# A change to a kernel

A Trainium2 kernel in raw Bass. Each change is traced through the code before it is run; then its result is given, and at the end why.

## The inputs

From the reference program:

~~~python
D_MODEL = 1024
BATCH = 1
SEQ = 1024
DEPTH = 1
ATT_HEADS = 8
ATT_HEAD_DIM = 64
ATT_WIDTH = ATT_HEADS * ATT_HEAD_DIM
Q_BLOCK = 128
CONV_WIDTH = 512
CONV_TAPS = 31
SC_WIDTH = 512
SC_TAPS = 3
N_BRANCH = 3
_IN_SIZES = (ATT_WIDTH, ATT_WIDTH, ATT_WIDTH, ATT_HEADS,
             CONV_WIDTH, CONV_WIDTH, SC_WIDTH, SC_WIDTH, SC_WIDTH)
IN_COLS = sum(_IN_SIZES)
IN_SPLITS = [sum(_IN_SIZES[:i + 1]) for i in range(len(_IN_SIZES) - 1)]
N_EXPERTS = 32
N_GROUPS = 8
EXPERTS_PER_GROUP = N_EXPERTS // N_GROUPS
TOP_K = 2
EXPERT_FF = 512
DISPATCH_BLOCK = 256
DEEPNORM_ALPHA = (2 * DEPTH) ** 0.25
DEEPNORM_BETA = (8 * DEPTH) ** -0.25
LN_EPS = 1e-5
kernel_name = "fox_conformer_shortconv_grouped_moe_deepnorm"
_drawn_inputs = setup_inputs
def setup_inputs(seed: int = 0) -> dict:
    key = jax.random.key(seed)
    ks = jax.random.split(key, 24)
    f32 = jnp.float32
    L, D = DEPTH, D_MODEL
    nrm = lambda k, shape: jax.random.normal(k, shape, f32)
    x = nrm(ks[0], (BATCH, SEQ, D))
    w_in = nrm(ks[1], (L, D, IN_COLS)) * D ** -0.5
    b_forget = 3.0 + 0.1 * nrm(ks[2], (L, ATT_HEADS))
    conv_w = nrm(ks[3], (L, CONV_TAPS, CONV_WIDTH)) * CONV_TAPS ** -0.5
    conv_b = 0.02 * nrm(ks[4], (L, CONV_WIDTH))
    conv_ln_g = 1.0 + 0.02 * nrm(ks[5], (L, CONV_WIDTH))
    conv_ln_b = 0.02 * nrm(ks[6], (L, CONV_WIDTH))
    sc_w = nrm(ks[7], (L, SC_TAPS, SC_WIDTH)) * SC_TAPS ** -0.5
    w_branch = nrm(ks[8], (L, N_BRANCH, ATT_WIDTH, D)) * (ATT_WIDTH ** -0.5 * DEEPNORM_BETA)
    w_gate = nrm(ks[9], (L, N_BRANCH, D, D)) * D ** -0.5
    b_gate = 0.02 * nrm(ks[10], (L, N_BRANCH, D))
    w_out = nrm(ks[11], (L, D, D)) * (D ** -0.5 * DEEPNORM_BETA)
    ln1_g = 1.0 + 0.02 * nrm(ks[12], (L, D))
    ln1_b = 0.02 * nrm(ks[13], (L, D))
    w_up = nrm(ks[14], (L, N_EXPERTS, D, 2 * EXPERT_FF)) * D ** -0.5
    w_down = nrm(ks[15], (L, N_EXPERTS, EXPERT_FF, D)) * (EXPERT_FF ** -0.5 * DEEPNORM_BETA)
    ln2_g = 1.0 + 0.02 * nrm(ks[16], (L, D))
    ln2_b = 0.02 * nrm(ks[17], (L, D))
    w_router = nrm(ks[18], (D, N_EXPERTS)) * D ** -0.5
    b_router = 0.01 * nrm(ks[19], (N_EXPERTS,))
    return {"x": x, "w_in": w_in, "b_forget": b_forget, "conv_w": conv_w,
            "conv_b": conv_b, "conv_ln_g": conv_ln_g, "conv_ln_b": conv_ln_b,
            "sc_w": sc_w, "w_branch": w_branch, "w_gate": w_gate, "b_gate": b_gate,
            "w_out": w_out, "ln1_g": ln1_g, "ln1_b": ln1_b, "w_up": w_up,
            "w_down": w_down, "ln2_g": ln2_g, "ln2_b": ln2_b,
            "w_router": w_router, "b_router": b_router}
def setup_inputs(seed=0):
    import zlib
    import numpy as np
    out = dict(_drawn_inputs(seed))
    spreads = {}
    factors = {'b_forget': 34.808,
     'conv_b': 3.859,
     'conv_ln_g': 4.329,
     'conv_ln_b': 7.729,
     'b_gate': 5.446,
     'ln2_g': 8.203,
     'ln2_b': 8.23}
    for name, (base, spread) in spreads.items():
        noise = np.random.default_rng([zlib.crc32(name.encode()), seed]).standard_normal(out[name].shape)
        drawn = base * np.exp(spread * noise) if base else spread * noise
        out[name] = __import__('jax').numpy.asarray(drawn.astype(out[name].dtype))
    for name, factor in factors.items():
        out[name] = (out[name] * factor).astype(out[name].dtype)
    return out
~~~

## The kernel

This version passes the check below. Parts that the changes do not touch are left out, as marked.

~~~python
import numpy as np
import concourse.bass as bass
from concourse import mybir
from contextlib import ExitStack
FP32 = mybir.dt.float32
FP32R = mybir.dt.float32r
BF16 = mybir.dt.bfloat16
I32 = mybir.dt.int32
ALU = mybir.AluOpType
ACT = mybir.ActivationFunctionType
AX = mybir.AxisListType
P = 128
SEQ = 1024
D = 1024
KT = D // P
TT = SEQ // P
HALF = 512
HEADS, DH = 8, 64
W = 512
CT = W // P
CTAPS, STAPS = 31, 3
NBR = 3
Q0, K0, V0, F0 = 0, W, 2 * W, 3 * W
A0 = F0 + HEADS
G0, B0, C0, H0 = A0 + W, A0 + 2 * W, A0 + 3 * W, A0 + 4 * W
KC = 4
RING = 4
ROW_CONVW = 0
ROW_SCW = CTAPS
ROW_CONVB = ROW_SCW + STAPS
ROW_LNG = ROW_CONVB + 1
ROW_LNB = ROW_LNG + 1
ROW_BGATE = ROW_LNB + 1
ROWS = ROW_BGATE + NBR * D // W
NE, NG, EPG, TOPK = 32, 8, 4, 2
FF = 512
NBLK = NE + (SEQ * TOPK) // P
NB1 = NBLK + 1
NO_TOK = 4 * SEQ
# ... lines 40 to 46 stand in the diff
STATIC = NE - 1
O_PIECE = 8
ALPHA = 2.0 ** 0.25
EPS = 1e-5
MASKED = -1e30
KB = 1024
PASSES = 3
CONV_LINKS = CTAPS + STAPS
LN_D = 5
KINDS = ("g", "a", "c", "h", "b", "q", "k", "v")
COL = dict(g=G0, a=A0, c=C0, h=H0, b=B0, q=Q0, k=K0, v=V0)
NCH = 2 * len(KINDS)
CB = CT * NCH
GT = 2 * KT
CC = CB + 2 * GT
STEPS = HEADS * TT
ORDER = (7, 0, 6, 1, 5, 2, 4, 3)
PAIRED = {2: 0, 3: 1, 6: 2, 7: 3}
AUG = DH + 4
STREAM = [("g", 0, 0), ("g", 0, 1), ("g", 1, 0), ("g", 1, 1), ("b", 0, 0)]
for _i in range(2, KT):
    STREAM += [("g", _i, 0), ("g", _i, 1), ("b", _i - 1, 0)]
STREAM += [("b", _t, 0) for _t in range(KT - 1, NBR * KT)]
CE = CC + len(STREAM)
POS = {_w: CC + _p for _p, _w in enumerate(STREAM)}
def program(nc, x, w_in, b_forget, conv_w, conv_b, conv_ln_g, conv_ln_b, sc_w,
            w_branch, w_gate, b_gate, w_out, ln1_g, ln1_b, w_up, w_down,
            ln2_g, ln2_b, w_router, b_router, out):
    ctx = ExitStack()
    base = (nc.sbuf_base + 127) // 128 * 128
    def at(name, shape, dtype, kb):
        return nc.alloc_sbuf_tensor_at(name, shape, dtype, offset=base + int(kb * KB))
    def sem(name):
        return ctx.enter_context(nc.semaphore(name))
    with ctx:
        ctx.enter_context(nc.sbuf_tensor("whole_map", [P, 207 * KB // 4], FP32))
        xt_hi = at("xt_hi", [P, KT, SEQ], FP32R, 0)
        xt_lo = at("xt_lo", [P, KT, SEQ], FP32R, 32)
        x_raw = at("x_raw", [P, TT, D], FP32, 64)
        qkv = at("qkv", [P, 3 * CT, SEQ], FP32, 64)
        conv = at("conv", [P, CT, SEQ], FP32, 112)
        sc1 = at("sc1", [P, SEQ], FP32, 128)
        q_raw = at("q_raw", [P, SEQ], FP32, 132)
        k_raw = at("k_raw", [P, SEQ], FP32, 136)
        vt_raw = at("vt_raw", [P, SEQ], FP32, 140)
        wf_raw = at("wf_raw", [P, KT, HEADS], FP32, 132)
        wf_hi = at("wf_hi", [P, KT, HEADS], FP32R, 132.5)
        wf_lo = at("wf_lo", [P, KT, HEADS], FP32R, 133)
        w_raw = at("w_raw", [P, RING, KC, P], FP32, 144)
        w_hi = at("w_hi", [P, RING, KC, P], FP32R, 152)
        w_lo = at("w_lo", [P, RING, KC, P], FP32R, 160)
        upad = at("upad", [P, CTAPS - 1 + SEQ], FP32, 168)
        sg = at("sg", [P, SEQ], FP32, 173)
        hpad = at("hpad", [P, STAPS - 1 + SEQ], FP32, 177)
        cbuf = at("cbuf", [P, SEQ], FP32, 182)
        scacc = at("scacc", [P, SEQ], FP32, 182)
        rows = at("rows", [ROWS, W], FP32, 186)
        fz = at("fz", [HEADS, SEQ], FP32, 188)
        fe = at("fe", [HEADS, SEQ], FP32, 192)
        fc = at("fc", [HEADS, SEQ], FP32, 196)
        f_hi = at("f_hi", [HEADS, SEQ], FP32R, 188)
        f_lo = at("f_lo", [HEADS, SEQ], FP32R, 200)
        o_att = at("o_att", [P, CT, SEQ], FP32, 64)
        gate_t = at("gate_t", [P, 2, SEQ], FP32, 80)
        q_dup = [at("q_dup0", [P, SEQ], FP32R, 188), at("q_dup1", [P, SEQ], FP32R, 88)]
        k_two = [at("k_two0", [P, SEQ], FP32R, 192), at("k_two1", [P, SEQ], FP32R, 92)]
        q_low = [at("q_low0", [AUG, SEQ], FP32R, 196), at("q_low1", [AUG, SEQ], FP32R, 96)]
        k_aug = [at("k_aug0", [AUG, SEQ], FP32R, 200), at("k_aug1", [AUG, SEQ], FP32R, 100)]
        v_two = at("v_two", [P, TT, 4, DH], FP32R, 104)
        pt_hi = [at("pt_hi0", [P, TT, 2 * P], FP32R, 112), at("pt_hi1", [P, KC, 2 * P], FP32R, 177)]
        pt_lo = [at("pt_lo0", [P, TT, 2 * P], FP32R, 120), at("pt_lo1", [P, KC, 2 * P], FP32R, 181)]
        prob = [at("prob0", [P, SEQ], FP32, 173), at("prob1", [P, HALF], FP32, 128)]
        o_half = at("o_half", [P, 2, 2 * P], FP32, 130)
        ident = at("ident", [P, P], FP32, 204)
        ident_b = at("ident_b", [P, P], BF16, 204.5)
        mask_b = at("mask_b", [P, 2 * P], BF16, 204.75)
        cols = at("cols", [P, ROWS, CT], FP32, 205.25)
        bf = at("bf", [HEADS, 1], FP32, 206)
        stat = at("stat", [P, 2, 16], FP32, 206.125)
        eps = at("eps", [P, 1], FP32, 206.0625)
# ... lines 127 to 176 left out
        e_of = at("e_of", [P, GRP, NG, EPG], FP32, 206.625)
        e4 = at("e4", [P, GRP, EPG], FP32, 206.875)
        rank4 = at("rank4", [P, GRP, EPG], FP32, 206.90625)
        oh4 = at("oh4", [P, TOPK, GRP, EPG], FP32, 206.9375)
        v4 = at("v4", [P, TOPK, GRP, EPG], FP32, 205.75)
        v_k = at("v_k", [P, TOPK, GRP], FP32, 205.8125)
        tab_a = at("tab_a", [P, 2, NE], FP32, 72)
        ev = at("ev", [P, 4, NE], FP32, 140)
        bmap = at("bmap", [P, NBLK - NE, NE], FP32, 140.75)
        oh_base = at("oh_base", [P, TOPK, TT, NE], FP32, 140.75)
        by_rank_o = at("by_rank_o", [P, 2, P], FP32, 140.75)
        cnt_i = at("cnt_i", [P, NE], I32, 143.25)
        rk_i = at("rk_i", [P, TOPK, TT], I32, 143.375)
        ovb = at("ovb", [P, TOPK, TT], FP32, 143.4375)
        rmod = at("rmod", [P, TOPK, TT], FP32, 143.5)
        blk_o = at("blk_o", [P, TOPK, TT], FP32, 143.5625)
        of_blk = at("of_blk", [P, NBLK - NE], FP32, 143.625)
        vals_o = at("vals_o", [P, 2, 2, NOV], FP32, 142)
        expert_i = at("expert_i", [P, NBLK], I32, 203)
        last_i = at("last_i", [P, 1], I32, 203.1875)
        tail_i = at("tail_i", [P, 1], I32, 203.9375)
        turn_i = at("turn_i", [P, 1], I32, 203.96875)
        tok_tab = at("tok_tab", [P, NB1], I32, 203.21875)
        gate_tab = at("gate_tab", [P, NB1], FP32, 203.65625)
        tok_i = at("tok_i", [P, 1], I32, 203.875)
        row_i = at("row_i", [P, 1], I32, 203.90625)
        e_hi = at("e_hi", [P, RSPL, D], FP32R, 0)
        e_lo = at("e_lo", [P, RSPL, D], FP32R, 24)
        xg = at("xg", [P, D], FP32, 48)
        xe_hi = at("xe_hi", [P, KT, P], FP32R, 52)
        xe_lo = at("xe_lo", [P, KT, P], FP32R, 56)
        ht_hi = at("ht_hi", [P, DNT, P], FP32R, 60)
        ht_lo = at("ht_lo", [P, DNT, P], FP32R, 62)
        ye = at("ye", [P, D], FP32, 76)
        sil = at("sil", [P, FF], FP32, 112)
        hid = at("hid", [P, FF], FP32, 114)
        e_raw = [at(f"e_raw{i}", [P, 2, D], FP32, kb) for i, kb in enumerate(RING_KB)]
        x1_scaled = at("x1_scaled", [P, D], FP32, 76)
        zin = at("zin", [P, TT, D], FP32, 80)
        zout = at("zout", [P, 4, D], FP32, 144)
        zsq = at("zsq", [P, D], FP32, 160)
        zst = at("zst", [P, TT, 16], FP32, 164)
        lng2 = at("lng2", [P, D], FP32, 124)
        lnb2 = at("lnb2", [P, D], FP32, 128)
        ps = ctx.enter_context(nc.psum_tensor("ps", [P, 8, HALF], FP32))
        forget_d = nc.dram_tensor("forget_d", [HEADS, 2, 4, SEQ], FP32, kind="Internal").ap()
        qkv_d = nc.dram_tensor("qkv_d", [3, W, SEQ], FP32, kind="Internal").ap()
        gates_d = nc.dram_tensor("gates_d", [GT, P, SEQ], FP32, kind="Internal").ap()
        conv_d = nc.dram_tensor("conv_d", [W, SEQ], FP32, kind="Internal").ap()
        sc_d = nc.dram_tensor("sc_d", [W, SEQ], FP32, kind="Internal").ap()
        x1_d = nc.dram_tensor("x1_d", [SEQ, D], FP32, kind="Internal").ap()
        z_d = nc.dram_tensor("z_d", [SEQ, D], FP32, kind="Internal").ap()
        rows_in, wf_in, forget_out = sem("rows_in"), sem("wf_in"), sem("forget_out")
        consts, pads, xt_t, xt_h, xt_l = sem("consts"), sem("pads"), sem("xt_t"), sem("xt_h"), sem("xt_l")
        cols_t, cols_ok, wf_h, wf_l, f_mm, f_act, f_dve = (sem(n) for n in (
            "cols_t", "cols_ok", "wf_h", "wf_l", "f_mm", "f_act", "f_dve"))
        raw_in = [sem(f"raw_in{i}") for i in range(RING)]
        hi_ok = sem("hi_ok")
        lo_ok = sem("lo_ok")
        w_used = sem("w_used")
        evac = [sem("evac0"), sem("evac1")]
        conv_chain = sem("conv_chain")
        sc_out, conv_out, conv_in, sc_in = sem("sc_out"), sem("conv_out"), sem("conv_in"), sem("sc_in")
        first_out, qkv_out = sem("first_out"), sem("qkv_out")
        qk_in, v_in, aug_in = sem("qk_in"), sem("v_in"), [sem("aug_in0"), sem("aug_in1")]
        qk_h, qk_l = sem("qk_h"), sem("qk_l")
        v_t, v_h, v_l = sem("v_t"), sem("v_h"), sem("v_l")
        s_ok, max_ok, exp_ok, inv_ok, norm_ok = sem("s_ok"), sem("max_ok"), sem("exp_ok"), sem("inv_ok"), sem("norm_ok")
        t_ok, pt_h, pt_l, o_ok, o_up, o_sum, p_zero = sem("t_ok"), sem("pt_h"), sem("pt_l"), sem("o_ok"), sem("o_up"), sem("o_sum"), sem("p_zero")
        g_mm, tanh_ok, gate_out, gate_in = sem("g_mm"), sem("tanh_ok"), [sem("gate_out0"), sem("gate_out1")], [sem("gate_in0"), sem("gate_in1")]
        ln_t, ln_copy, ln_stats, ln_dve, ln_t2, ln_act = (sem(n) for n in ("ln_t", "ln_copy", "ln_stats", "ln_dve", "ln_t2", "ln_act"))
        br_h, br_l, gate_ok, merge_ok, merge_chain = sem("br_h"), sem("br_l"), sem("gate_ok"), sem("merge_ok"), sem("merge_chain")
        wo_in = [sem(f"wo_in{i}") for i in range(3)]
        wo_h, wo_l, par6_in, xres_in = sem("wo_h"), sem("wo_l"), sem("par6_in"), [sem("xres_in0"), sem("xres_in1")]
        ms_h, ms_l, y_mm, y1_ok, ln6, x1_ok, x1_out = (sem(n) for n in (
            "ms_h", "ms_l", "y_mm", "y1_ok", "ln6", "x1_ok", "x1_out"))
        rt_t1, rt_c, rt_mm, r_max = (sem(n) for n in ("rt_t1", "rt_c", "rt_mm", "r_max"))
        r_const, r_chain, r_exp, r_sel, r_cnt, r_vals, r_tab, r_done = (sem(n) for n in (
            "r_const", "r_chain", "r_exp", "r_sel", "r_cnt", "r_vals", "r_tab", "r_done"))
        o_vals, o_tab, tab_copy = sem("o_vals"), sem("o_tab"), sem("tab_copy")
# ... lines 257 to 262 stand in the diff
        th_ok, ht_h, ht_l, ye_ok, ye_out = sem("th_ok"), sem("ht_h"), sem("ht_l"), sem("ye_ok"), sem("ye_out")
        par9_in, x1s_ok, z_init = sem("par9_in"), sem("x1s_ok"), sem("z_init")
        z_sum, z_mean, z_var, ln9 = sem("z_sum"), sem("z_mean"), sem("z_var"), sem("ln9")
        out_ok, out_dma = sem("out_ok"), [sem(f"out_dma{u}") for u in range(4)]
        std3, std6, std9 = sem("std3"), sem("std6"), sem("std9")
        passed = sem("passed")
        block = ctx.enter_context(nc.Block())
        def flat(b, n=2):
            return ps[:, b:b + n, :].rearrange("p a b -> p (a b)")
        def tiles(b, n=2):
            return ps[:, b:b + n, :].rearrange("p a (k n) -> p (a k) n", n=P)
        def item(b, s):
            return XT * b - DNT + s
        def raw_slot(b, s):
            return item(b, s) // 2 % RRAW if isinstance(b, int) else item(STATIC, s) // 2 % RRAW
        def raw_count(b, s):
            if isinstance(b, int) and b <= STATIC:
                return item(b, s) // 2 // RRAW + 1
            return b - RTURN
        RTURN = STATIC - raw_count(STATIC, 0)
        for _s in range(XT):
            assert raw_count(STATIC, _s) == STATIC - RTURN
        def ntiles(r):
            return r + 1
        def x_bank(t):
            return (0, 2, 4, 6, 2, 4, 6, 2)[t]
        def s_bank(n):
            return flat(0) if n % 2 == 0 else ps[:, 2, :]
        def o_bank(j):
            return ps[:, 3, 0:2 * P]
        def b_bank(t):
            return 0 if t < KT else 2 - 2 * (t % 2)
        def g_bank(i):
            return 0 if i == 0 else 6
        def ln_bank(t):
            return 2 + t % 4
        def attended(n):
            return 4 * (n // TT) + PAIRED[n % TT]
        def nkeys(r):
            return 2 * (r // 2) + 2
        @block.sync
        def _(sp):
            def load_x(t):
                sp.dma_start(x_raw[:, t, :], x[0, t * P:(t + 1) * P, :]).then_inc(tile_in[t], 16)
            def raw(c):
                if c < CB:
                    kind, half = KINDS[c % NCH // 2], c % 2
                    j = c // NCH
                    src = w_in[0, half * KC * P:(half + 1) * KC * P, j * P + COL[kind]:(j + 1) * P + COL[kind]]
                elif c < CC:
                    m, half = (c - CB) // 2, c % 2
                    src = w_gate[0, 1 + m // KT, half * KC * P:(half + 1) * KC * P, m % KT * P:(m % KT + 1) * P]
                else:
                    kind, j, half = STREAM[c - CC]
                    if kind == "g":
                        src = w_gate[0, 0, half * KC * P:(half + 1) * KC * P, j * P:(j + 1) * P]
                    else:
                        src = w_branch[0, j // KT, :, j % KT * P:(j % KT + 1) * P]
                sp.wait_ge(lo_ok, c + 1)
                sp.dma_start(w_raw[:, c % RING], src.rearrange("(k p) n -> p k n", p=P)).then_inc(raw_in[c % RING], 16)
            def load_qk(h):
                i, u = h // 2, h % 2
                if h >= 1:
                    sp.wait_ge(qk_l, 2 * h)
                    sp.wait_ge(qk_h, 3 * h)
                for s, dst in ((0, q_raw), (1, k_raw)):
                    for half in range(2):
                        sp.dma_start(dst[half * DH:(half + 1) * DH, :], qkv_d[s, i * P + u * DH:i * P + (u + 1) * DH, :]).then_inc(qk_in, 16)
            def load_v(i):
                if i >= 1:
                    sp.wait_ge(v_t, 2 * i)
                sp.dma_start(vt_raw[:], qkv_d[2, i * P:(i + 1) * P, :]).then_inc(v_in, 16)
            for t in range(4):
                load_x(t)
            raw(0)
            raw(1)
            for t in range(4, TT):
                load_x(t)
            raw(2)
            raw(3)
# ... lines 343 to 351 left out
                    raw(i * NCH + c)
                sp.wait_ge(evac[0], i * (len(KINDS) // 2) + 4)
                sp.dma_start(sc_d[i * P:(i + 1) * P, :], sc1[:]).then_inc(sc_out, 16)
                if i == 1:
                    sp.wait_ge(first_out, 48)
                    load_qk(0)
                    load_v(0)
            for c in range(CB, CB + RING):
                raw(c)
            load_qk(1)
            for n in range(STEPS):
                m, q = n // 4, n % 4
                if n % TT == 6 and n // TT + 2 < HEADS:
                    load_qk(n // TT + 2)
                if n % (2 * TT) == 4 and n // (2 * TT) + 1 < HEADS // 2:
                    load_v(n // (2 * TT) + 1)
                if q < 2:
                    raw(CB + 2 * (m + 2) + q)
            def load_wo(k):
                if k >= 3:
                    sp.wait_ge(wo_l, k - 2)
                sp.dma_start(wo_raw[:, k % 3, :], w_out[0, k * P:(k + 1) * P, :]).then_inc(wo_in[k % 3], 16)
            def load_gate(t):
                sp.wait_ge(merge_ok, t - 1)
                sp.dma_start(gate_s[t % 2][:], gates_d[t - KT]).then_inc(gate_in[t % 2], 16)
            for c in range(CC + 4, CE + 6):
                if c < CE:
                    raw(c)
                if c == CC + 6:
                    sp.wait_ge(o_ok, 4 * HEADS)
                    sp.wait_ge(conv_out, 16 * CT)
                    sp.dma_start(conv[:], conv_d.rearrange("(j p) n -> p j n", p=P)).then_inc(conv_in, 16)
                if c == CC + 9:
                    sp.wait_ge(br_l, CT)
                    for k in range(3):
                        load_wo(k)
                t = c - 5 - POS["b", KT, 0] + KT
                if KT <= t < NBR * KT:
                    load_gate(t)
                if t == KT + 1:
                    sp.dma_start(sc_raw[:], sc_d.rearrange("(j p) n -> p j n", p=P)).then_inc(sc_in, 16)
                if KT + 3 <= t < 2 * KT:
                    load_wo(t - KT)
            sp.wait_ge(wo_l, KT)
            sp.dma_start(w_rt[:], w_router.rearrange("(k p) n -> p k n", p=P)).then_inc(par6_in, 16)
            sp.dma_start(b_rt[:], b_router).then_inc(par6_in, 16)
            sp.wait_ge(w_used, POS["b", 2 * KT - 1, 0] + 1 + RING)
            sp.dma_start(lng1[:], ln1_g[0].partition_broadcast(P)).then_inc(par6_in, 16)
            sp.dma_start(lnb1[:], ln1_b[0].partition_broadcast(P)).then_inc(par6_in, 16)
            def fetch(k):
                b, i = (0, k) if k < UPT // 2 else ((k + 2) // 6, (k + 2) % 6)
                if k >= RRAW:
                    sp.wait_ge(e_all, 2 * (k - RRAW + 1))
                if i < UPT // 2:
                    src = w_up[0, b, 2 * i * P:2 * (i + 1) * P, :]
                else:
                    src = w_down[0, b - 1, (2 * i - UPT) * P:(2 * i + 2 - UPT) * P, :]
                sp.dma_start(e_raw[k % RRAW][:], src.rearrange("(k p) n -> p k n", p=P)).then_inc(eraw_in[k % RRAW], 16)
            for t in range(2):
                sp.dma_start(x_res[t][:], x[0, t * P:(t + 1) * P, :]).then_inc(xres_in[t], 16)
            sp.wait_ge(merge_ok, NBR * KT)
            for t in range(TT):
                if t + 2 < TT:
                    sp.wait_ge(y1_ok, t + 1)
                    sp.dma_start(x_res[t % 2][:], x[0, (t + 2) * P:(t + 3) * P, :]).then_inc(xres_in[t % 2], 16)
                sp.wait_ge(x1_ok, t + 1)
                sp.dma_start(x1_d[t * P:(t + 1) * P, :], x1[:]).then_inc(x1_out, 16)
                if 1 <= t < XT // 2:
                    fetch(UPT // 2 + t - 1)
                if t == TT - 3:
                    sp.wait_ge(ms_l, 2 * TT)
                    fetch(0)
                    fetch(1)
                if t == TT - 2:
                    fetch(2)
                    fetch(3)
                    sp.wait_ge(y_mm, TT - 1)
                    sp.wait_ge(y1_ok, TT - 1)
                    fetch(9)
            sp.wait_ge(y_mm, TT)
# ... lines 432 to 450 stand in the diff
                dn_e = nc.sync.value_load(expert_i[0:1, bass.ds(b - 1, 1)], min_val=0, max_val=NE - 1)
                for s in range(0, UPT, 2):
                    fetch_of(b - 1, s, raw_slot(b, s), w_up[0, bass.ds(up_e, 1), s * P:(s + 2) * P, :])
                for s in range(0, DNT, 2):
                    fetch_of(b - 1, UPT + s, raw_slot(b, UPT + s), w_down[0, bass.ds(dn_e, 1), s * P:(s + 2) * P, :])
# ... lines 456 to 461 stand in the diff
            for t in range(TT):
                sp.wait_ge(out_ok, t + 1)
                sp.dma_start(out[0, t * P:(t + 1) * P, :], zout[:, t % 4, :]).then_inc(out_dma[t % 4], 16)
            for u in range(4):
                sp.wait_ge(out_dma[u], 16 * TT // 4)
        @block.gpsimd
        def _(pool):
            nc.gpsimd.memset(ident[:], 0.0).then_inc(consts, 1)
            nc.gpsimd.memset(mask_b[:, 0:P], 0.0).then_inc(consts, 1)
            nc.gpsimd.memset(mask_b[:, P:2 * P], MASKED).then_inc(consts, 1)
            pool.wait_ge(consts, 3)
            nc.gpsimd.affine_select(out=ident[:], in_=ident[:], compare_op=ALU.not_equal, fill=1.0,
                                    base=0, pattern=[[-1, P]], channel_multiplier=1).then_inc(consts, 1)
            nc.gpsimd.affine_select(out=mask_b[:, 0:P], in_=mask_b[:, 0:P], compare_op=ALU.is_ge, fill=MASKED,
                                    base=0, pattern=[[-1, P]], channel_multiplier=1).then_inc(consts, 1)
            pool.wait_ge(consts, 5)
            nc.gpsimd.tensor_copy(ident_b[:], ident[:]).then_inc(consts, 1)
            nc.gpsimd.memset(eps[:], EPS).then_inc(consts, 1)
            nc.gpsimd.memset(upad[:, 0:CTAPS - 1], 0.0).then_inc(pads, 1)
            nc.gpsimd.memset(hpad[:, 0:STAPS - 1], 0.0).then_inc(pads, 1)
            def store_qkv(i):
                done = first_out if i == 0 else qkv_out
                for s, ok in ((0, evac[1]), (1, evac[0]), (2, evac[1])):
                    pool.wait_ge(ok, i * (len(KINDS) // 2) + (4 if s == 0 else 5))
                    pool.dma_start(qkv_d[s, i * P:(i + 1) * P, :], qkv[:, s * CT + i, :]).then_inc(done, 16)
            def split_qk(h):
                u = h % 2
                pool.wait_ge(qk_h, 3 * h + 2)
                nc.gpsimd.tensor_tensor(k_two[u][DH:P, :], k_raw[DH:P, :], k_two[u][DH:P, :], ALU.subtract).then_inc(qk_l, 1)
                nc.gpsimd.tensor_tensor(q_low[u][0:DH, :], q_raw[0:DH, :], q_dup[u][0:DH, :], ALU.subtract).then_inc(qk_l, 1)
            def load_aug(h):
                if h >= 2:
                    pool.wait_ge(s_ok, TT * (h - 1))
                for s, dst in ((0, q_low[h % 2]), (1, k_aug[h % 2])):
                    pool.dma_start(dst[DH:AUG, :], forget_d[h, s]).then_inc(aug_in[h % 2], 16)
            def store_gate(m):
                pool.wait_ge(tanh_ok, 2 * m + 4)
                pool.dma_start(gates_d[m], gate_t[:, m % 2, :]).then_inc(gate_out[m % 2], 16)
            for i in range(CT):
                if i == 3:
                    pool.wait_ge(f_dve, 6)
                    for side, row, src in ((0, 0, f_hi), (0, 1, f_lo), (0, 2, fc), (0, 3, fc),
                                           (1, 0, fe), (1, 1, fe), (1, 2, f_hi), (1, 3, f_lo)):
                        pool.dma_start(forget_d[:, side, row, :], src[:]).then_inc(forget_out, 16)
                    pool.wait_ge(forget_out, 128)
                    load_aug(0)
                    split_qk(0)
                store_qkv(i)
                pool.wait_ge(conv_chain, (i + 1) * CONV_LINKS)
                pool.dma_start(conv_d[i * P:(i + 1) * P, :], conv[:, i, :]).then_inc(conv_out, 16)
            pool.wait_ge(qkv_out, 16 * 3 * (CT - 1))
            load_aug(1)
            def clear_p(n, done):
                r = ORDER[n % TT]
                for i, p in enumerate((pt_hi, pt_lo)):
                    if done + i:
                        pool.wait_ge(p_zero, done + i)
                    nc.gpsimd.memset(p[n % 2][:, r + 1, 0:P].bitcast(FP32), 0.0).then_inc(p_zero, 1)
            pool.wait_ge(conv_out, 16 * CT)
            pool.wait_ge(evac[0], 1 + CT * len(KINDS) // 2)
            pool.wait_ge(qk_l, 2)
            for i, n in enumerate((2, 5, 1)):
                clear_p(n, 2 * i)
            for n in range(STEPS):
                if n % TT == 2 and n > TT:
                    pool.wait_ge(o_ok, attended(n - 3) + 1)
                    pool.wait_ge(qk_l, 2 * (n // TT + 1))
                    clear_p(n - 1, 4 + 4 * (n // TT))
                if n % TT == 5:
                    pool.wait_ge(o_ok, attended(n - 3) + 1)
                    pool.wait_ge(qk_l, 2 * min(n // TT + 2, HEADS))
                    clear_p(n + 1, 6 + 4 * (n // TT))
                if n % TT == 0 and 2 <= n // TT + 1 < HEADS:
                    load_aug(n // TT + 1)
                if n % 4 == 1 and n >= 4:
                    store_gate(n // 4 - 1)
                if n % TT == 3 and n // TT + 1 < HEADS:
                    pool.wait_ge(p_zero, 6 + 4 * (n // TT))
                    split_qk(n // TT + 1)
            store_gate(GT - 1)
# ... lines 542 to 559 left out
            with nc.gpsimd.Fori(0, TT) as t:
                pool.wait_ge(x1_ok, t + 1)
                pool.wait_ge(z_init, 16 * t)
                pool.sem_inc(passed, 1)
                nc.gpsimd.tensor_scalar(x1_scaled[:], x1[:], ALPHA, None, ALU.mult).then_inc(x1s_ok, 1)
                pool.wait_ge(x1s_ok, t + 1)
                pool.dma_start(z_d[bass.ds(t * P, P), :], x1_scaled[:]).then_inc(z_init, 16)
            def gather(b):
                if isinstance(b, int):
# ... lines 569 to 571 left out
                else:
                    tok = tok_i[:]
                    pool.wait_ge(xg_in, 16 * b)
                    pool.sem_inc(passed, 1)
# ... lines 576 to 578 left out
                pool.sem_inc(passed, 1)
# ... lines 580 to 582 left out
            def scatter(b1):
                if isinstance(b1, int):
                    row = tok_tab[:, b1 - 1:b1]
                else:
                    row = row_i[:]
                    pool.wait_ge(ye_out, 16 * (b1 - 1))
                    pool.sem_inc(passed, 1)
# ... lines 590 to 592 left out
                pool.sem_inc(passed, 1)
# ... lines 594 to 598 left out
            pool.sem_inc(tok_ok, NE)
            pool.sem_inc(row_ok, NE - 4)
            pool.wait_ge(x1_out, 16 * TT)
# ... lines 602 to 620 left out
        def _(pe):
# ... lines 622 to 630 left out
            pe.sem_inc(w_used, RING)
            pe.sem_inc(e_used, RSPL)
            pe.sem_inc(tx_ok, 1)
# ... lines 634 to 884 left out
            def weights(n, s0, stat, s, banks, nk):
                pe.wait_ge(e_all, n + 1)
# ... lines 887 to 902 left out
            def expert_step(b):
                pe.wait_ge(xe_l, b + 1)
                pe.wait_ge(hid_ok, b)
                for s in range(XT):
# ... lines 907 to 912 left out
                    if s < UPT:
                        weights(item(b, s), UPT + s, (xe_hi, xe_lo), s, 0, UPT)
                    else:
                        weights(item(b, s), UPT + s, (ht_hi, ht_lo), s - UPT, 2, DNT)
# ... lines 917 to 923 left out
            for b in range(1, STATIC):
# ... lines 925 to 929 left out
            with nc.tensor.Fori(STATIC, last_b + 1) as b:
# ... lines 931 to 934 left out
            for s in range(DNT):
                weights(item(last_b + 1, s), UPT + s, (ht_hi, ht_lo), s, 2, DNT)
        @block.scalar
        def _(act):
            act.sem_inc(tanh_ok, 2)
            act.sem_inc(ye_ok, 1)
            act.sem_inc(evac[0], 1)
# ... lines 942 to 1154 left out
            def split(b, s, count=None):
                r = raw_slot(b, s)
                act.wait_ge(eraw_in[r], 16 * (raw_count(b, s) if count is None else count))
                act.wait_ge(e_used, item(b, s) + 1)
# ... lines 1159 to 1168 left out
            def result(b1, extra=0):
                act.wait_ge(e_used, UPT + b1 * XT + RSPL - extra)
                if not isinstance(b1, int) or b1 > 1:
                    act.wait_ge(ye_out, 16 * (b1 - 1))
                nc.scalar.activation(ye[:], flat(2), ACT.Copy, scale=gate_tab[:, bass.ds(b1 - 1, 1)]).then_inc(ye_ok, 1)
            def step(b):
                for s in range(XT):
                    split(b, s)
                    if s == 3 and (not isinstance(b, int) or b > 1):
# ... lines 1178 to 1180 left out
                silu(b, UPT + (b - 1) * XT + UPT)
# ... lines 1182 to 1190 left out
            for b in range(1, STATIC):
# ... lines 1192 to 1196 left out
            with nc.scalar.Fori(STATIC, tail + 3) as b:
# ... lines 1198 to 1215 left out
        def _(dve):
# ... lines 1217 to 1232 left out
            dve.sem_inc(lo_ok, RING)
            dve.sem_inc(evac[1], 1)
            dve.sem_inc(sc_out, 16)
            dve.sem_inc(pt_l, 1)
# ... lines 1237 to 1416 left out
            def centre(src, st, gain, link, std, count):
# ... lines 1418 to 1420 left out
                dve.sem_inc(passed, 1)
# ... lines 1422 to 1430 left out
            def norm6(t, x1_used):
# ... lines 1432 to 1434 left out
                if x1_used:
                    dve.wait_ge(rt_t1, t)
                    dve.wait_ge(x1_out, 16 * t)
                    dve.wait_ge(x1s_ok, t)
# ... lines 1439 to 1446 left out
            def select(g):
# ... lines 1448 to 1484 left out
                for t in range(GRP):
                    n = g * GRP + t
                    route(V.tensor_tensor(prev_b[:, n + 1], prev_b[:, n], sel_b[:, n], ALU.add))
                    if t == 0:
                        dve.sem_inc(r_sel, 1)
# ... lines 1490 to 1500 left out
            def ranks(g):
# ... lines 1502 to 1507 left out
                dve.sem_inc(r_vals, 1)
# ... lines 1509 to 1523 left out
                    ranks(1)
            ranks(2)
            select(3)
            values(3)
            ranks(3)
            dve.wait_ge(r_tab, 2)
            tab = ps[:, 7, 6 * NE:8 * NE].rearrange("p (c b) -> p c b", c=2)
            route(V.scalar_tensor_tensor(tok_tab[:, 0:NE], tab_a[:, 0, :], float(NO_TOK), tab[:, 0, :], ALU.add, ALU.add))
            dve.sem_inc(r_done, 1)
            route(V.tensor_tensor(gate_tab[:, 0:NE], tab_a[:, 1, :], tab[:, 1, :], ALU.add))
            dve.sem_inc(r_done, 1)
            count, extra, upto, base_e = (ev[:, j, :] for j in range(4))
            def overflow(part):
                if part == 0:
                    dve.wait_ge(o_tab, 1)
                    route(V.tensor_scalar(cnt_i[:], ps[:, 7, 8 * NE:9 * NE], float(P - 1), None, ALU.add))
                    route(V.tensor_scalar(cnt_i[:], cnt_i[:], P.bit_length() - 1, None, ALU.arith_shift_right))
                elif part == 1:
                    route(V.tensor_copy(count, cnt_i[:]))
                    route(V.tensor_scalar(extra, count, -1.0, 0.0, ALU.add, ALU.max))
                    route(V.tensor_tensor_scan(upto, ones_e[:], extra, 0.0, ALU.mult, ALU.add))
                elif part == 2:
                    route(V.tensor_scalar(last_i[:], upto[:, NE - 1:NE], float(NE - 1), None, ALU.add))
                    route(V.tensor_scalar(tail_i[:], upto[:, NE - 1:NE], float(NE - 3), None, ALU.add))
                    route(V.tensor_scalar(turn_i[:], upto[:, NE - 1:NE], float(NE - RTURN), None, ALU.add))
                    route(V.scalar_tensor_tensor(base_e, upto, float(NE - 1), extra, ALU.add, ALU.subtract))
                    route(V.tensor_scalar(upto, upto, float(NE), None, ALU.add))
                elif part == 3:
                    route(V.tensor_tensor(bmap[:], wide(biota[:, 0:NBLK - NE], NE), upto.unsqueeze(1).to_broadcast([P, NBLK - NE, NE]), ALU.is_ge))
                    route(V.tensor_reduce(of_blk[:], bmap[:], AX.X, ALU.add))
                    route(V.tensor_scalar(expert_i[:, NE:NBLK], of_blk[:], float(NE - 1), None, ALU.min))
                elif part == 4:
                    route(V.tensor_copy(rk_i[:], rank_k[:]))
                    route(V.tensor_scalar(rk_i[:], rk_i[:], P.bit_length() - 1, None, ALU.arith_shift_right))
                    route(V.tensor_copy(ovb[:], rk_i[:]))
                    route(V.scalar_tensor_tensor(rmod[:], ovb[:], -float(P), rank_k[:], ALU.mult, ALU.add))
                elif part == 5:
                    route(V.tensor_tensor(oh_base[:], flat_oh(slice(0, TT)), base_e.unsqueeze(1).unsqueeze(1).to_broadcast([P, TOPK, TT, NE]), ALU.mult))
                    route(V.tensor_reduce(blk_o[:], oh_base[:], AX.X, ALU.add))
                elif part == 6:
                    route(V.scalar_tensor_tensor(blk_o[:], ovb[:], 1.0, blk_o[:], ALU.is_ge, ALU.mult))
                    route(V.tensor_tensor(blk_o[:], blk_o[:], ovb[:], ALU.add))
            def overflow_piece(i):
                k, t = i // TT, i % TT
                if i > 1:
                    dve.wait_ge(o_tab, i)
                go(V.tensor_scalar(by_rank_o[:, i % 2], iota_p[:], rmod[:, k, t:t + 1], None, ALU.is_equal))
                go(V.tensor_scalar(vals_o[:, i % 2, 0], biota[:], blk_o[:, k, t:t + 1], tokm[:, t:t + 1], ALU.is_equal, ALU.mult))
                go(V.tensor_scalar(vals_o[:, i % 2, 1], biota[:], blk_o[:, k, t:t + 1], gates[:, k, t:t + 1], ALU.is_equal, ALU.mult))
                wait_all()
                dve.sem_inc(o_vals, 1)
            def overflow_tables():
                dve.wait_ge(o_tab, TOPK * TT + 1)
                tab = ps[:, 7, 10 * NE:10 * NE + 2 * NOV].rearrange("p (c b) -> p c b", c=2)
                route(V.tensor_scalar(tok_tab[:, NE:NB1], tab[:, 0, :], float(NO_TOK), None, ALU.add))
                route(V.tensor_copy(gate_tab[:, NE:NB1], tab[:, 1, :]))
                dve.sem_inc(r_done, 1)
            def split_first(s):
                dve.wait_ge(e_h, s + 1)
                nc.vector.tensor_tensor(e_lo[:, s % RSPL, :], e_raw[s // 2][:, s % 2, :], e_hi[:, s % RSPL, :], ALU.subtract).then_inc(e_all, 1)
            def split(b, s):
                dve.wait_ge(e_h, item(b, s) + 1)
                sp_ = (UPT + s) % RSPL
                nc.vector.tensor_tensor(e_lo[:, sp_, :], e_raw[raw_slot(b, s)][:, s % 2, :], e_hi[:, sp_, :], ALU.subtract).then_inc(e_all, 1)
            def split_x(b):
                dve.wait_ge(xe_h, b + 1)
                nc.vector.tensor_tensor(xe_lo[:], tiles(4), xe_hi[:], ALU.subtract).then_inc(xe_l, 1)
            def hidden(b):
                dve.wait_ge(sil_ok, b + 1)
                nc.vector.tensor_tensor(hid[:], ps[:, 0, :], sil[:], ALU.mult).then_inc(hid_ok, 1)
            def split_h(b):
                dve.wait_ge(ht_h, b + 1)
                nc.vector.tensor_tensor(ht_lo[:], tiles(6, 1), ht_hi[:], ALU.subtract).then_inc(ht_l, 1)
            for s in range(4):
                split_first(s)
            split_x(0)
            for s in range(4, UPT):
                split_first(s)
            hidden(0)
            split_x(1)
# ... lines 1604 to 1613 stand in the diff
                    overflow(b - 1)
                if O_PIECE <= b < O_PIECE + TOPK * TT:
                    overflow_piece(b - O_PIECE)
                if b == O_PIECE + TOPK * TT + 1:
                    overflow_tables()
            last_b = nc.vector.value_load(last_i[0:1, 0:1], min_val=NE - 1, max_val=NBLK - 1)
            with nc.vector.Fori(STATIC, last_b + 1) as b:
                step(b)
            for s in range(DNT):
                split(last_b + 1, s)
            split_h(last_b)
            link = Chain(ln9)
            dve.wait_ge(par9_in, 32)
            for t in range(TT):
                st, z = zst[:, t, :], zout[:, t % 4, :]
                if t >= 4:
                    dve.wait_ge(out_dma[t % 4], 16)
                dve.wait_ge(z_mean, t + 1)
                link(nc.vector.scalar_tensor_tensor(z, zin[:, t, :], st[:, 1:2], lng2[:], ALU.add, ALU.mult))
                dve.wait_ge(std9, t + 1)
                link(nc.vector.reciprocal(st[:, 4:5], st[:, 3:4]))
                nc.vector.scalar_tensor_tensor(z, z, st[:, 4:5], lnb2[:], ALU.mult, ALU.add).then_inc(out_ok, 1)
_INS = ["x", "w_in", "b_forget", "conv_w", "conv_b", "conv_ln_g", "conv_ln_b", "sc_w", "w_branch", "w_gate",
        "b_gate", "w_out", "ln1_g", "ln1_b", "w_up", "w_down", "ln2_g", "ln2_b", "w_router", "b_router"]
def kernel(**inputs):
    import concourse.bacc as bacc
    from concourse.bass_utils import run_bass_kernel_spmd
    nc = bacc.Bacc("TRN2", target_bir_lowering=False, num_devices=1)
    arrays = {"in_" + n: np.ascontiguousarray(inputs[n]) for n in _INS}
    args = [nc.dram_tensor(n, a.shape, mybir.dt.from_np(a.dtype), kind="ExternalInput").ap() for n, a in arrays.items()]
    out = nc.dram_tensor("out_0", (1, SEQ, D), FP32, kind="ExternalOutput").ap()
    program(nc, *args, out)
    return run_bass_kernel_spmd(nc, [arrays], core_ids=[0]).results[0]["out_0"]
~~~

## The check

Each version is built for the chip and then run in the instruction-level simulator with its race detector on. The run must end, and the outputs must be finite and agree with the reference within bounds. A version can fail by a data race, a semaphore race, a deadlock, NaN or inf, wrong values, a read of memory that it has not written, or a refusal by the build. The simulator fills memory that was never written with NaN and refuses most reads of bytes that still belong to an earlier tile.

## Change 1, to the kernel above

~~~diff
--- before.py
+++ after.py
@@ -40,7 +40,7 @@
 UPT, DNT = D // P, FF // P
 XT = UPT + DNT
 RSPL = 6
-RING_KB = (80, 88, 96, 104, 144, 152, 160, 168, 176, 116, 192, 132, 184, 64)
+RING_KB = (80, 88, 96, 104, 144, 152, 160, 168, 176, 116, 192, 132, 124, 184, 64)
 GRP = 2
 NOV = NB1 - NE
 RRAW = len(RING_KB)
@@ -257,6 +257,7 @@
         eraw_in = [sem(f"eraw_in{i}") for i in range(RRAW)]
         e_h, e_used = sem("e_h"), sem("e_used")
         e_all = sem("e_all")
+        late_ok = sem("late_ok")
         tile_in = [sem(f"tile_in{t}") for t in range(TT)]
         xg_zero, tok_ok, row_ok, xg_in = sem("xg_zero"), sem("tok_ok"), sem("row_ok"), sem("xg_in")
         tx_ok, xe_h, xe_l, sil_ok, hid_ok = sem("tx_ok"), sem("xe_h"), sem("xe_l"), sem("sil_ok"), sem("hid_ok")
@@ -432,19 +433,20 @@
             fetch(10)
             sp.wait_ge(rt_mm, TT)
             fetch(11)
+            sp.wait_ge(x1_out, 16 * TT)
+            sp.wait_ge(x1s_ok, TT)
+            fetch(12)
             sp.wait_ge(r_tab, 2)
             sp.wait_ge(xg_in, 16)
-            fetch(12)
+            fetch(13)
             sp.wait_ge(o_tab, 1)
-            fetch(13)
-            sp.dma_start(lng2[:], ln2_g[0].partition_broadcast(P)).then_inc(par9_in, 16)
-            sp.dma_start(lnb2[:], ln2_b[0].partition_broadcast(P)).then_inc(par9_in, 16)
+            fetch(14)
             for k in range(RRAW, item(STATIC, 0) // 2):
                 fetch(k)
             sp.wait_ge(r_done, 3)
             last_b = nc.sync.value_load(last_i[0:1, 0:1], min_val=NE - 1, max_val=NBLK - 1)
             def fetch_of(b, s, slot, src):
-                sp.wait_ge(e_all, b * XT + s)
+                sp.wait_ge(late_ok, (b + 1) * (XT // 2) + s // 2 + 1)
                 sp.dma_start(e_raw[slot][:], src.rearrange("a (k p) n -> p (a k) n", p=P)).then_inc(eraw_in[slot], 16)
             with nc.sync.Fori(STATIC, last_b + 1) as b:
                 up_e = nc.sync.value_load(expert_i[0:1, bass.ds(b, 1)], min_val=0, max_val=NE - 1)
@@ -456,6 +458,8 @@
             last_e = nc.sync.value_load(expert_i[0:1, bass.ds(last_b, 1)], min_val=0, max_val=NE - 1)
             for s in range(0, DNT, 2):
                 fetch_of(last_b, s, raw_slot(last_b, s), w_down[0, bass.ds(last_e, 1), s * P:(s + 2) * P, :])
+            sp.dma_start(lng2[:], ln2_g[0].partition_broadcast(P)).then_inc(par9_in, 16)
+            sp.dma_start(lnb2[:], ln2_b[0].partition_broadcast(P)).then_inc(par9_in, 16)
             sp.wait_ge(ye_out, 16 * (last_b + 1))
             for t in range(TT):
                 sp.dma_start(zin[:, t, :], z_d[t * P:(t + 1) * P, :]).then_inc(tile_in[t], 16)
@@ -1604,10 +1608,14 @@
             def step(b):
                 for s in range(XT):
                     split(b, s)
+                    if s % 2 and (not isinstance(b, int) or 0 <= item(b, s) // 2 + RRAW - item(STATIC, 0) // 2 < XT // 2):
+                        dve.wait_ge(e_all, item(b, s) + 1)
+                        dve.sem_inc(late_ok, 1)
                     if s == 7:
                         split_h(b - 1)
                 hidden(b)
                 split_x(b + 1)
+            dve.sem_inc(late_ok, STATIC * (XT // 2))
             for b in range(1, STATIC):
                 step(b)
                 if 1 <= b <= 7:
~~~

### Trace

1. Hunks in order.
 - `RING_KB` gains 124 at index 12; 184 moves to 13, 64 to 14; `RRAW` is 15.
 - A semaphore `late_ok` is declared, and `eraw_in` grows by one.
 - SP: `fetch(12)` (bytes 124..132 KB) comes after `x1_out` and `x1s_ok`; the old two become `fetch(13)` and `fetch(14)`; `lng2`/`lnb2` loads leave this place; `fetch_of` waits on `late_ok`.
 - SP: those loads reappear after the last `fetch_of`.
 - DVE: `step` waits on `e_all` and increments `late_ok`; a start value `STATIC * (XT // 2)` is added.

2. Slot arithmetic. UPT=8, DNT=4, XT=12, STATIC=31, so `item(31,0)`=368, pair 184. Pairs 184..189 mod 15 are slots 4..9, and 184//15 = 189//15 = 12, so `raw_count` is 13 for every s and the assert holds. RTURN=18. Slot 4 is fetched statically by k=4,19,...,169, 12 times; slot 9 by 9,...,174, 12 times. The dynamic block 31 makes the 13th, and ACT's `b - RTURN` gives 13. The final down halves reuse slots 4 and 5 with count last_b+1-18, which is also what `turn_i` yields: upto+14 with last_b=upto+31. Counts agree.

3. Is `late_ok` aligned with slot reuse? The condition `0 <= item//2 + 15 - 184 < 6` picks pairs 169..174: block 28 at s=7,9,11 and block 29 at s=1,3,5. Starting at 186, pair 169 brings 187. SP in block 31 passes b-1=30: 31*6+0+1=187, for slot 4, whose previous holder is pair 169. Last pair: 192 for slot 9, pair 174. Block 32 asks 193, reached at step(31), s=1, which freed slot 4. The tail with last_b=31, s=0 asks 32*6+1=193, s=2 asks 194: step(31) at s=1 and s=3. Each wait meets exactly the needed increment.

4. Can the sequencer's `sem_inc` run before the split finishes reading? `dve.wait_ge(e_all, item(b, s) + 1)` precedes it, and `e_all` is raised by the splits' own `.then_inc(e_all, 1)`; the PSUM page of the Trainium skill says engine-attached updates fire on completion. ACT's reading of the raw slot precedes `e_h`, which the split awaited. Only DVE raises `late_ok`, so no foreign increment can satisfy it.

5. Deadlock? `fetch(183)` waits `e_all >= 338`, and `r_done >= 3` comes from block 25's `overflow_tables`. SP then needs 187, raised by block 28 without any dynamic fetch. Static blocks up to 30 use pairs through 183, all issued earlier. `fetch(12)`'s waits depend on SP's own stores and the pool's x1 loop, both issued before any need of slot 12. No cycle appears.

6. Who else owns 124..132 KB when `fetch(12)` starts? Printed: ring slot 9 ends at 124, slot 11 begins at 132, `lng2` is 124..128, `lnb2` 128..132. Buffers declared in the omitted lines may have lived there. The preceding waits cover x1's store (`x1_out`), pool's scaling (`x1s_ok`), the router matmuls (`rt_mm`) and, through `x1_ok`, the norm. Routing scratch in the omitted lines cannot be placed; no printed line puts a live buffer there.

7. `lng2`/`lnb2` now share slot 12. Its last static pair is 177, items 354 and 355, block 29. Their loads follow a `late_ok` wait of (last_b+1)*6+2, so DVE has completed step(last_b) through s=3, beyond `e_all` 356. Dynamic slots 4..9 start at 144,152,160,168,176,116, the last ending at 124. `par9_in >= 32` still precedes DVE's reads.

8. Shifted slots against the last phase. The final down slots are 144..160, which `zout` overwrites; `zsq` and `zst` sit in slot 6. DVE's first `zout` write waits `z_mean`, fed by `zin`, loaded after `ye_out >= 16 * (last_b + 1)`, hence after PE consumed every split. `zin` at 80..112 overlaps static slots 0..3 only. These orders hold.

9. Moved prefetches: index 13 at 184 keeps `r_tab`/`xg_in`, index 14 at 64 keeps `o_tab`. `fetch(k)` from 15 waits `e_all >= 2*(k-14)`: k=15 needs 2, exactly pair 0. Two semaphores more leave the total near 156 of 256 on the core, of which some are reserved. The 186 start increment has no printed legality limit.

10. The riskiest new access is `fetch(12)` into 124..132; the waits on `x1_out`, `x1s_ok` and `rt_mm` close every printed user. The counts and slots elsewhere agree exactly. The forecast is a pass, with the unseen buffer map as the remaining doubt.

Verdict before the run: it passes the check (chance of passing: 80 in 100).

### Result

The version passed the check. It also gave the right result on a Trainium2 chip.

## Why change 1 passed

A near version failed with a data race:

~~~text
RaceCondition: Single-core race (core 0)
WRITE(e_raw4_194) without proper synchronization with prior op WRITE(e_raw4_194) that updates eraw_in4 to 208, but this WRITE only waited on eraw_in4 >= 192. Both are SDMA packets (numbered per (queue, engine) ring, over the whole run, in the order their producers registered them): prior is packets on HWDGE queue of SP (qSPDynamicHW) engines 0,1,2,3,4,5,6,7,8,9,10,11,12,13,14,15 (#422 on engine 0); current is packets on HWDGE queue of SP (qSPDynamicHW) engines 0,1,2,3,4,5,6,7,8,9,10,11,12,13,14,15 (#428 on engine 0): same ring (engine 0), but no packet from #422 up to (not including) #428 carr [cut]
[cut]
~~~

From that version to this one:

~~~diff
--- before.py
+++ after.py
@@ -1609,6 +1609,5 @@
                 for s in range(XT):
                     split(b, s)
-                    k = item(b, s) // 2 if isinstance(b, int) else item(STATIC, 0) // 2
-                    if s % 2 and item(STATIC, 0) // 2 <= k + RRAW * isinstance(b, int):
+                    if s % 2 and (not isinstance(b, int) or 0 <= item(b, s) // 2 + RRAW - item(STATIC, 0) // 2 < XT // 2):
                         dve.wait_ge(e_all, item(b, s) + 1)
                         dve.sem_inc(late_ok, 1)
~~~

The easiest place to break is the number of `late_ok` increments. SP's dynamic fetches for block b ask for b*6+1 to b*6+6. The counter starts at 186, and the static blocks must add exactly six. The line that ensures this is `0 <= item(b, s) // 2 + RRAW - item(STATIC, 0) // 2 < XT // 2`. It admits pairs 169 to 174, the last static holders of slots 4 to 9, so the counter stands at 192 when the dynamic loop begins. The value 193, which allows slot 4's next refill, then comes only from step 31 at s=1.

The near version had no upper bound: pairs 169 to 183 all counted, 15 instead of six. It reached 193 at pair 175 in block 29 and 201 before the loop. The refill of slot 4 therefore passed before its 13th load was consumed. The message fits: the prior write takes `eraw_in4` to 208 (13*16), while the next write was ordered only after 192 (12*16). Whether that next write was block 32's or the final down load depends on `last_b`, which is not shown. The deciding rule, one increment per freed slot in the order the waits count, comes from the code; the message confirms it.

The trace in hindsight. The forecast was right. Step 3 decided it, by running the count from 186 through pairs 169 to 174 and matching 193 to step 31 at s=1; step 4 added that the increment follows the split's completion. Step 9's "near 156 of 256" agrees with the printed semaphore declarations, which add up to 156 after the change; step 6 could not place omitted buffers in 124..132 KB. The pass shows no fault there, and settles the start increment of 186 left open in step 9. Step 10 named `fetch(12)` as the riskiest access; the near run points instead at the count that step 3 closed.

To carry over. When a slot-release semaphore is raised only for selected static trips before a dynamic loop, count the increments at both ends of the selecting condition: each extra one lets a later refill pass before its slot is free.
